# A change to a kernel

A Trainium2 kernel in raw Bass. Each change is traced through the code before it is run; then its result is given, and at the end why.

## The inputs

From the reference program:

~~~python
D_MODEL = 2048
BATCH = 1
SEQ = 256
DEPTH = 1
HEAD_DIM = 128
N_HEADS_DSA = 8
N_HEADS_MOBA = 8
KV_LATENT = 256
IDX_HEADS = 16
IDX_DIM = 64
DSA_TOPK_MAX = 256
MOBA_BLOCK = 256
MOBA_TOPK_MAX = 3
N_MEM = 256
N_HEADS_MEM = 4
D_FF = -(-8 * D_MODEL // (3 * 256)) * 256
ATTN_Q_BLOCK = 128
MOBA_Q_BLOCK = 64
DSA_WIDTH = N_HEADS_DSA * HEAD_DIM
MOBA_WIDTH = N_HEADS_MOBA * HEAD_DIM
MEM_WIDTH = N_HEADS_MEM * HEAD_DIM
SPLIT_SIZES = (DSA_WIDTH, KV_LATENT, IDX_HEADS * IDX_DIM, IDX_DIM, IDX_HEADS,
               MOBA_WIDTH, MOBA_WIDTH, MOBA_WIDTH, D_MODEL, D_MODEL)
IN_WIDTH = sum(SPLIT_SIZES)
ALPHA = (2.0 * DEPTH) ** 0.25
BETA = (8.0 * DEPTH) ** -0.25
LN_EPS = 1e-5
CHUNK = 64
Q_BLOCK = 128
N_HEADS = 4
BRANCH_W = N_HEADS * HEAD_DIM
N_BRANCH = 3
LEFT_CHUNKS = 8
BAND = (LEFT_CHUNKS + 1) * CHUNK
MAX_REL = 128
N_REL = 2 * MAX_REL + 1
QKVG_COLS = N_BRANCH * 4 * BRANCH_W
IN_COLS = QKVG_COLS + N_HEADS + N_BRANCH * D_MODEL
EPS = 1e-6
NEG = -1e30
def setup_inputs(seed=0):
    out = dict(first_inputs(seed))
    for name, value in second_inputs(seed + 1).items():
        if name != "x":
            out[name + "_2"] = value
    return out
def setup_inputs(seed=0):
    import zlib
    import numpy as np
    out = dict(_drawn_inputs(seed))
    spreads = {}
    factors = {'b_gate': 8.0,
     'kv_norm_g': 8.0,
     'idx_k_norm_g': 8.0,
     'idx_k_norm_b': 8.0,
     'norm_g_2': 7.067,
     'b_f_2': 64.0,
     'b_gate_2': 8.0,
     'qk_norm_g_2': 8.0}
    for name, (base, spread) in spreads.items():
        noise = np.random.default_rng([zlib.crc32(name.encode()), seed]).standard_normal(out[name].shape)
        drawn = base * np.exp(spread * noise) if base else spread * noise
        out[name] = __import__('jax').numpy.asarray(drawn.astype(out[name].dtype))
    for name, factor in factors.items():
        out[name] = (out[name] * factor).astype(out[name].dtype)
    return out
~~~

## The kernel

This version passes the check below. Parts that the changes do not touch are left out, as marked.

~~~python
from contextlib import ExitStack, contextmanager
import concourse.bass as bass
from concourse import mybir
F32 = mybir.dt.float32
F32R = mybir.dt.float32r
ACT = mybir.ActivationFunctionType
ALU = mybir.AluOpType
AX = mybir.AxisListType
ds = bass.ds
P = 128
S = 256
R = S // P
D = 2048
KT = D // P
HD = 128
NB = 512
GK = 2
# ... lines 18 to 20 left out
LAT, IDX_H, IDX_D = 256, 16, 64
# ... lines 22 to 30 left out
NEG = -1e30
# ... lines 32 to 34 left out
C_QDSA = 0
C_LAT = C_QDSA + H_DSA * HD
# ... lines 37 to 44 left out
KIDX_W = IDX_D + IDX_H
FIRST_W = LAT + KIDX_W
# ... lines 47 to 57 left out
class Counts:
    def __init__(self, engine, per):
        self.engine, self.per, self.local, self.loop_at = engine, per, {}, None
        self.base = {name: 1 for names in TOKENS.values() for name in names}
    def value(self, name, back=0):
        fixed = self.base.get(name, 0) + self.local.get(name, 0) - back
        if self.loop_at is None:
            return fixed
        i, key = self.loop_at
        step = self.per.get((key, name), 0)
        assert fixed > 0 or step == 0 or self.per.get("counting"), (key, name, fixed)
        return fixed + i * step if step else fixed
    def next(self, name, n=1):
        self.local[name] = self.local.get(name, 0) + n
        return self.value(name)
    def mark(self, mark, name):
        self.per[("mark", mark)] = self.value(name)
    def at(self, mark):
        return self.per.get(("mark", mark), 1)
# ... lines 77 to 94 left out
def two_blocks(nc, a, out, per):
    ctx = ExitStack()
    with ctx:
# ... lines 98 to 100 left out
        def sem(name):
            if name not in sems:
                sems[name] = ctx.enter_context(nc.semaphore("s_" + name))
            return sems[name]
# ... lines 105 to 107 left out
        x_hi = sb("x_hi", [P, KT, S], F32R)
        x_lo = sb("x_lo", [P, KT, S], F32R)
        vec_a = sb("vec_a", [P, D])
        vec_b = sb("vec_b", [P, D])
        ident = sb("ident", [P, P])
# ... lines 113 to 130 left out
        stats = sb("stats", [P, R, 4, 6])
        mv = sb("mv", [P, R, 2])
        sd = sb("sd", [P, R * 4])
        rstd = sb("rstd", [P, R * 4])
# ... lines 135 to 166 left out
        g_col = sb("g_col", [P, KT], F32)
# ... lines 168 to 172 left out
        (_, gate_b) = shared(("pad", [P, 3 * 8 * S], F32), ("gate_b", [P, R, D], F32))
        x_res = sb("x_res", [P, R, D])
# ... lines 175 to 184 left out
        x_in = gate_a
# ... lines 186 to 189 left out
        def flat(x):
            return x.rearrange("p a n -> p (a n)")
# ... lines 192 to 194 left out
        def _(sp):
            c = Counts("sp", per)
            def group(w, row, col, n=NB):
                slot = c.local.get("g", 0) + (c.base.get("g", 0))
                slot %= SLOTS
                back = c.value("g", SLOTS - 1)
                if some(back):
                    sp.wait_ge(sem("lo_done"), back)
                for at, width_, to in ((col, n, 0),) if n == NB else ((C_LAT, LAT, 0), (C_KIDX, KIDX_W, LAT)):
                    src = w[row:row + GK * P, ds(at, width_)].rearrange("(t p) n -> p t n", p=P)
                    sp.dma_start(stage[:, slot, :, to:to + width_], src).then_inc(sem(f"landed{slot}"), 16)
                c.next("g")
            def blockw(w, row, col, kts=KT, n=NB):
                for j in range(kts // GK):
                    group(w, row + j * GK * P, col, n)
# ... lines 210 to 216 stand in the diff
            for b in range(2):
                blockw(a["w_in"], 0, C_VM + b * NB)
            for gcol, wo in ((C_GA, a["w_o_dsa"]), (C_GB, a["w_o_moba"])):
                blocks(f"gate{gcol}", a["w_in"], 0, gcol, 4)
                blocks(f"up{gcol}", wo, 0, 0, 4, 8)
            blocks("w_out", a["w_out"], 0, 0, 4)
            for b in range(2):
                blockw(a["w_kv_mem"], 0, b * NB)
# ... lines 225 to 247 left out
            for b in range(4):
                sp.wait_ge(sem("tile_out1"), c.at(f"final{b}"))
                sp.dma_start(out[:, b * NB:(b + 1) * NB].rearrange("(r p) n -> p r n", p=P),
                             x_res[:, :, b * NB:(b + 1) * NB]).then_inc(sem("out"), 16)
            sp.wait_ge(sem("out"), 16 * 4)
        @block.gpsimd
        def _(pool):
            c = Counts("pool", per)
            def load(dst, src, name, **how):
# ... lines 257 to 265 stand in the diff
            load(vec_a[:, :], rows(a["b_gate"][0, :]), "vec")
# ... lines 267 to 277 stand in the diff
            pool.wait_ge(sem("pool_step"), c.next("pool_step"))
            pool.memset(strict_t[:, :], 0.0).then_inc(sem("pool_step"), 1)
            pool.wait_ge(sem("pool_step"), c.next("pool_step"))
            pool.memset(lower[:, :], 1.0).then_inc(sem("pool_step"), 1)
            pool.wait_ge(sem("pool_step"), c.next("pool_step"))
            pool.iota(bias_m[:, 0:P], pattern=[[1, P]], base=0, channel_multiplier=-1,
                      allow_small_or_imprecise_dtypes=True).then_inc(sem("pool_step"), 1)
            pool.wait_ge(sem("pool_step"), c.next("pool_step"))
            pool.iota(bias_m[:, P:CW], pattern=[[1, S]], base=-P, channel_multiplier=-1,
                      allow_small_or_imprecise_dtypes=True).then_inc(sem("pool_step"), 1)
            pool.wait_ge(sem("pool_step"), c.next("pool_step"))
            for t, (lo, hi) in enumerate(TILE_COLS):
                pool.affine_select(out=causal[:, lo:hi], in_=causal[:, lo:hi], compare_op=ALU.is_ge,
                                   fill=NEG, base=t * P, pattern=[[-1, hi - lo]], channel_multiplier=1)\
                    .then_inc(sem("pool_step"), 1)
                pool.wait_ge(sem("pool_step"), c.next("pool_step"))
                pool.affine_select(out=bias_m[:, lo:hi], in_=bias_m[:, lo:hi], compare_op=ALU.is_ge,
                                   fill=NEG, base=t * P, pattern=[[-1, hi - lo]], channel_multiplier=1)\
                    .then_inc(sem("pool_step"), 1)
                pool.wait_ge(sem("pool_step"), c.next("pool_step"))
            for t, (lo, hi) in enumerate(((0, S), (S, CW))):
                pool.affine_select(out=strict_t[:, lo:hi], in_=strict_t[:, lo:hi], compare_op=ALU.is_gt,
                                   fill=NEG, base=0, pattern=[[1, hi - lo]], channel_multiplier=-1)\
                    .then_inc(sem("pool_step"), 1)
                pool.wait_ge(sem("pool_step"), c.next("pool_step"))
            pool.affine_select(out=lower[:, :], in_=lower[:, :], compare_op=ALU.is_ge, fill=0.0,
                               base=0, pattern=[[-1, P]], channel_multiplier=1).then_inc(sem("pool_step"), 1)
            pool.wait_ge(sem("pool_step"), c.next("pool_step"))
            pool.memset(score[:, :], 0.0).then_inc(sem("const"), 1)
# ... lines 307 to 310 left out
            for edge, at in ((row[:, 0:side], side), (row[:, side + 2 * MAX_REL + 1:], side + 2 * MAX_REL)):
                pool.tensor_copy(edge, row[:, at:at + 1].to_broadcast([H_B2, side])).then_inc(sem("pool_step"), 1)
                pool.wait_ge(sem("pool_step"), c.next("pool_step"))
            load(ext, row, "ext")
            pool.wait_ge(sem("tp_free"), c.at("q_idx"))
            pool.tensor_copy(qi_st[:, :, :], qi_t[:, 0:2, :]).then_inc(sem("qi_staged"), 1)
            with c.loop(pool, "qk_m", 3) as i:
                pool.wait_ge(sem("idx_done"), c.next("idx_done", 4))
                pool.tensor_copy(qi_st[:, :, :], qi_t[:, ds(i * 2 + 2, 2), :]).then_inc(sem("qi_staged"), 1)
# ... lines 320 to 326 left out
            def stage_heads(name, n, q_src, v_src):
                with c.loop(pool, name, n) as i:
                    pool.wait_ge(sem("s_done"), i + c.at(name + "s"))
                    pool.tensor_copy(q_st[:, :], flat(q_src[:, ds(i, 1), :])).then_inc(sem("q_staged"), 1)
                    pool.wait_ge(sem("o_done"), i + c.at(name + "o"))
                    pool.tensor_copy(v_st[:, :, :], v_src[:, :, ds(i * HD, HD)]).then_inc(sem("v_staged"), 1)
            stage_heads("moba", H_MOBA, qkm_t[:, 0:H_MOBA, :], vm)
            pool.wait_ge(sem("tile_out1"), c.at("merged"))
# ... lines 335 to 337 left out
            pool.wait_ge(sem("tp_free"), c.at("fed"))
# ... lines 339 to 341 left out
            load(qk_g[:, :], a["qk_norm_g"].rearrange("n p -> p n"), "small2",
                 allow_slow_non_contiguous=True)
            load(bf_v[:, :], rows(a["b_f"]), "small2")
            load(wf[:, :, :], a["w_in_2"][:, C_F:C_F + H_B2].rearrange("(t p) n -> p t n", p=P), "small2")
            pool.memset(upto[:, :, :], 1.0).then_inc(sem("pool_step"), 1)
            pool.wait_ge(sem("pool_step"), c.next("pool_step"))
            for t in range(R):
# ... lines 349 to 359 stand in the diff
                pool.wait_ge(sem("tp_free"), c.at(f"q2_{n}"))
                pool.wait_ge(sem("tile_out1"), c.at(f"v2_{n}"))
                stage_heads(f"branch{n}", H_B2, q2_t if n < 2 else k2_t, v2)
                if n < 2:
                    pool.wait_ge(sem("tile_out1"), c.at(f"gates2_{n}"))
                    load(vec_a[:, :], rows(a["b_gate_2"][0, (n + 1) * D:(n + 2) * D]), "vec")
                if n == 0:
                    pool.wait_ge(sem("s_read"), c.at("forget"))
# ... lines 368 to 373 left out
        def _(pe):
            c = Counts("pe", per)
            mm, T = nc.tensor.matmul, nc.tensor.transpose
            def group(kt, first, last, hi, lo, n=NB):
                slot = (c.base.get("g", 0) + c.local.get("g", 0)) % SLOTS
                pe.wait_ge(sem("lo_done"), c.next("lo_done"))
                for r in range(R):
                    if first and some(c.value(f"tile_out{r}")):
                        pe.wait_ge(sem(f"tile_out{r}"), c.value(f"tile_out{r}"))
                    for t in range(GK):
                        rows = slice(r * P, (r + 1) * P)
                        for k, (x, w) in enumerate(((hi, w_hi), (hi, w_lo), (lo, w_hi))):
                            ins = mm(ps[:, ACC + r, 0:n], x[:, kt + t, rows], w[:, slot, t, 0:n],
                                     start=first and t == 0 and k == 0, stop=last and t == GK - 1 and k == 2)
                    if r == 1:
                        ins.then_inc(sem("w_used"), 1)
                    elif last:
                        ins.then_inc(sem("tile0_done"), 1)
                c.next("g")
            def weights(kts=KT, hi=x_hi, lo=x_lo, n=NB, hook=None, before=None):
                groups = kts // GK
# ... lines 395 to 412 left out
            def left(r):
                pe.wait_ge(sem(f"tile_out{r}"), c.value(f"tile_out{r}"))
# ... lines 415 to 424 left out
            def feed_weights(src, ready, **how):
                pe.wait_ge(sem("tp_free"), c.value("tp_free"))
                for t in range(2):
                    ready(t)
                    feed_batch(src, t)
                last = how.pop("hook", None)
                def before(j):
                    issued = min(j + 2, KT // 2)
                    pe.wait_ge(sem("tp_free"), c.value("tp_free", issued - j - 1))
                def after(j):
                    if j + 2 < KT // 2:
                        ready(j + 2)
                        feed_batch(src, j + 2)
# ... lines 438 to 449 stand in the diff
                    for k, (q, keys) in enumerate(pairs):
                        ins = mm(ps[:, SC, lo:hi], q[:, t * P:(t + 1) * P], keys(hi - lo),
# ... lines 452 to 464 left out
            def outputs():
                pe.wait_ge(sem("pt_ready"), c.value("pt_ready"))
                pe.wait_ge(sem("o_free"), c.value("o_free"))
                pe.wait_ge(sem("v_staged"), c.next("v_staged"))
                weigh(OT, 0, v_st[:, 0, :], v_st[:, 1, :]).then_inc(sem("o_done"), 1)
# ... lines 470 to 476 stand in the diff
            feed_weights(x_in, x_landed, n=FIRST_W)
            with c.loop(pe, "q_idx", 2):
# ... lines 479 to 482 left out
            for r in range(R):
                T(ps[:, TP, r * P:(r + 1) * P], kidx2[:, r, :], ident[:, :])
            T(ps[:, TP, S:S + P], kidx2[:, 0, :], ident[:, :]).then_inc(sem("tp_done"), 1)
# ... lines 486 to 585 left out
            with c.loop(pe, "up_b", 4):
                weights(kts=8, hi=oh, lo=ol)
            for r in range(R):
                pe.wait_ge(sem(f"tile_out{r}"), c.value(f"tile_out{r}"))
            pe.wait_ge(sem("summed"), c.at("summed1"))
            feed_weights(gate_a, lambda t: None)
            with c.loop(pe, "w_out", 3):
                weights()
            pe.wait_ge(sem("mem"), 16)
# ... lines 595 to 601 stand in the diff
                pe.wait_ge(sem(f"tile_out{r}"), c.value(f"tile_out{r}"))
            def mem_scores(h):
                pe.wait_ge(sem("s_read"), c.value("s_read", 1))
# ... lines 605 to 624 left out
                             probs_t[:, kt * S:(kt + 1) * S], start=kt == 0, stop=kt == 1)
                ins.then_inc(sem("o_done"), 1)
                c.next("o_free")
# ... lines 628 to 634 stand in the diff
                with c.loop(pe, f"ffn_in{f0}", nf if f0 else nf - 1):
                    weights()
                    weights()
                    turn(left)
                pe.wait_ge(sem("tp_free"), c.value("tp_free"))
                if nf == 4:
                    with c.loop(pe, f"ffn_out{f0}", 4):
                        weights(kts=4 * nf, hi=ff_h, lo=ff_l)
# ... lines 643 to 646 left out
            def forget_logits(j):
# ... lines 648 to 655 left out
            for n in range(3):
# ... lines 657 to 668 left out
                def forget_at(j):
# ... lines 670 to 678 left out
                            ins = mm(ps[:, AUX, 0:S], ones[:, :], aux_a[:, t * S:(t + 1) * S],
                                     start=t == 0, stop=t == 1)
                        ins.then_inc(sem("f_done"), 1)
# ... lines 682 to 688 stand in the diff
                weights(hook=forget_at)
                weights(hook=turn_raw)
                pe.wait_ge(sem("tp_free"), c.value("tp_free"))
                with c.loop(pe, f"branch{n}", 4) as i:
                    def soft(j):
                        if j == 0:
                            pe.wait_ge(sem("q_staged"), c.next("q_staged"))
                            scores([(q_st, lambda m: k2_t[:, ds(i, 1), 0:m])])
# ... lines 697 to 723 left out
            for r in range(R):
                pe.wait_ge(sem(f"tile_out{r}"), c.value(f"tile_out{r}"))
            pe.wait_ge(sem("summed"), c.at("summed2"))
# ... lines 727 to 730 left out
        def _(act):
            c = Counts("act", per)
            def split():
                g = c.value("hi")
                if isinstance(g, int) and g >= N_GROUPS:
                    return
                slot = (c.base.get("hi", 0) + c.local.get("hi", 0)) % SLOTS
                parts = 2 if isinstance(g, int) and g < KT // GK else 1
                act.wait_ge(sem(f"landed{slot}"), c.next(f"landed{slot}", 16 * parts))
                used = c.value("hi", SLOTS - 1)
                if some(used):
                    act.wait_ge(sem("w_used"), used)
                n = width(g)
                act.activation(w_hi[:, slot, :, 0:n], stage[:, slot, :, 0:n], ACT.Copy)\
# ... lines 745 to 752 stand in the diff
            def tile_done(r):
                if r == 0:
# ... lines 755 to 757 left out
            def evac(dst, func=ACT.Copy, nat_free=True, scale=None):
                for r in range(R):
# ... lines 760 to 763 left out
                    act.activation(dst(r), ps[:, ACC + r, :], func, scale=by).then_inc(sem(f"tile_out{r}"), 1)
# ... lines 765 to 783 left out
            def feed_weights(dst, scale=None, hook=None):
                for t in range(2):
                    hi_batch(dst[:, 2 * t:2 * t + 2, :], t, scale)
                def after(j):
                    if j + 2 < KT // 2:
                        hi_batch(dst[:, 2 * j + 4:2 * j + 6, :], j + 2, scale)
                    if hook:
                        hook(j)
                weights(hook=after)
# ... lines 793 to 809 left out
            for name in TOKENS["act"]:
                act.nop().then_inc(sem(name), 1)
# ... lines 812 to 839 left out
            with c.loop(act, "dsa", 4) as i:
# ... lines 841 to 844 left out
                def dsa(j):
# ... lines 846 to 856 left out
                    elif j == 5:
                        out_hi(flat(oh[:, ds(i * 2, 1), :]))
                    elif j == 6:
                        probs_out("x_done")
                    elif j == 7:
                        aux_out(aux_b, "o_done")
                        out_hi(flat(oh[:, ds(i * 2 + 1, 1), :]))
# ... lines 864 to 873 stand in the diff
            up("up_a", gate_a)
            with c.loop(act, "moba", 4) as i:
                def moba(j):
                    if j in (0, 3):
                        if j == 3:
                            out_hi(flat(oh[:, ds(i * 2, 1), :]))
# ... lines 880 to 934 left out
            for f0, nf in FFN_PARTS:
# ... lines 936 to 942 left out
                else:
                    with c.loop(act, f"ffn_out{f0}", 2):
                        for b in range(2):
                            weights(kts=4 * nf)
# ... lines 947 to 949 left out
            act.activation(wf2[:, :, 0:H_B2], wf[:, :, :], ACT.Copy).then_inc(sem("wf_hi"), 1)
            def squares(j):
# ... lines 952 to 958 stand in the diff
                    ins = act.activation(logits[:, r, :], x_res[:, r, n * NB:(n + 1) * NB], ACT.Square,
                                         accum_out=ssq[:, r * 4 + n:r * 4 + n + 1])
# ... lines 961 to 969 left out
            for n in range(3):
# ... lines 971 to 994 left out
                with c.loop(act, f"branch{n}", 4) as i:
# ... lines 996 to 1009 left out
                    def both(j):
                        (soft if n < 2 else stick)(j)
                        if j == 5:
                            c.next("o_done")
                            act.wait_ge(sem("y_ready"), c.next("y_ready"))
                            act.activation(flat(y_h[:, ds(i, 1), :]), aux_a[:, 0:S], ACT.Copy)\
# ... lines 1016 to 1026 stand in the diff
            feed_weights(x_hi)
            skip_block()
            for b in range(3):
# ... lines 1030 to 1032 left out
        def _(dve):
            c = Counts("dve", per)
            def split():
                g = c.value("lo_done")
                if isinstance(g, int) and g >= N_GROUPS:
                    return
                slot = (c.base.get("lo_done", 0) + c.local.get("lo_done", 0)) % SLOTS
                dve.wait_ge(sem("hi"), c.next("hi"))
                n = width(g)
                dve.tensor_tensor(w_lo[:, slot, :, 0:n], stage[:, slot, :, 0:n],
# ... lines 1043 to 1050 stand in the diff
            def tile_done(r):
                if r == 0:
                    dve.wait_ge(sem("tile0_done"), c.next("tile0_done"))
# ... lines 1054 to 1086 left out
            def feed_weights(hi, lo, scale=None, norm=None):
                def batch(t):
                    if norm and t % 2 == 0:
                        norm(t // 2)
                    lo_batch(hi[:, 2 * t:2 * t + 2, :], lo[:, 2 * t:2 * t + 2, :], t, scale)
                for t in range(2):
                    batch(t)
                weights(hook=lambda j: batch(j + 2) if j + 2 < KT // 2 else None)
            def inverse_root(x, n, mean, eps):
                dve.tensor_scalar(sd[:, 0:n], x, mean, eps, ALU.mult, ALU.add).then_inc(sem("var"), 1)
                dve.wait_ge(sem("root"), c.next("root"))
                dve.reciprocal(rstd[:, 0:n], sd[:, 0:n]).then_inc(sem("dve_step"), 1)
                dve.wait_ge(sem("dve_step"), c.next("dve_step"))
            def logits_in(bias, op=ALU.add):
                dve.wait_ge(sem("s_done"), c.next("s_done"))
                dve.wait_ge(sem("t_done"), c.value("t_done"))
                dve.scalar_tensor_tensor(out=logits[:, 0, 0:CW], in0=ps[:, SC, 0:CW], scalar=SCALE,
                                         in1=bias, op0=ALU.mult, op1=op).then_inc(sem("s_read"), 1)
# ... lines 1105 to 1107 left out
                ins.then_inc(sem("dve_step"), 1)
                dve.wait_ge(sem("dve_step"), c.next("dve_step"))
                dve.tensor_scalar(nmax[:, :], nmax[:, :], -1.0, None, ALU.mult).then_inc(sem("nmax"), 1)
            def normalise(tiles, x, ready=("exp_done",)):
                dve.wait_ge(sem(ready[0]), c.next(ready[0]))
                dve.reciprocal(rinv[:, :], rsum[:, :]).then_inc(sem("dve_step"), 1)
                dve.wait_ge(sem("dve_step"), c.next("dve_step"))
# ... lines 1115 to 1120 left out
            def out_lo(hi, lo):
                dve.wait_ge(sem("oh_done"), c.next("oh_done"))
                c.next("o_done")
                dve.tensor_tensor(lo, ps[:, OT, 0:S], hi.bitcast(F32), ALU.subtract).then_inc(sem("o_free"), 1)
            def gates_in(gate, vec, i, by=None):
                for r in range(R):
# ... lines 1127 to 1133 left out
                    ins.then_inc(sem(f"tile_out{r}"), 1)
                    c.next(f"tile_out{r}")
            def gated(gate, merged, i, add):
                dve.wait_ge(sem("gate_ready"), c.next("gate_ready"))
                cols = ds(i * NB, NB)
                for r in range(R):
                    tile_done(r)
                    dst = gate if add else merged
                    dve.tensor_tensor(dst[:, r, cols], ps[:, ACC + r, :], gate[:, r, cols], ALU.mult)\
                       .then_inc(sem(f"tile_out{r}"), 1)
                    c.next(f"tile_out{r}")
                if add:
                    for r in range(R):
                        dve.wait_ge(sem(f"tile_out{r}"), c.value(f"tile_out{r}"))
                        dve.tensor_tensor(merged[:, r, cols], merged[:, r, cols], gate[:, r, cols], ALU.add)\
                            .then_inc(sem("summed"), 1)
                        dve.wait_ge(sem("summed"), c.next("summed"))
            def residual(i, alpha, stat):
                cols = ds(i * NB, NB)
                for r in range(R):
                    tile_done(r)
# ... lines 1155 to 1163 stand in the diff
                    dve.bn_aggr(mv[:, r, :], flat(stats[:, r, :, :])).then_inc(sem("dve_step"), 1)
# ... lines 1165 to 1183 stand in the diff
                split()
            feed_weights(x_hi, x_lo)
            for r in range(R):
# ... lines 1187 to 1189 left out
                dve.tensor_scalar(w_idx[:, r, :], ps[:, ACC + r, LAT + IDX_D:FIRST_W],
                                  IDX_D ** -0.5 * IDX_H ** -0.5, None, ALU.mult)\
                   .then_inc(sem(f"tile_out{r}"), 1)
                dve.wait_ge(sem(f"tile_out{r}"), c.next(f"tile_out{r}"))
                dve.bn_stats(stats[:, r, 0, :], kidx2[:, r, 0:IDX_D]).then_inc(sem("dve_step"), 1)
                dve.wait_ge(sem("dve_step"), c.next("dve_step"))
                dve.bn_aggr(mv[:, r, :], stats[:, r, 0, :]).then_inc(sem("dve_step"), 1)
                dve.wait_ge(sem("dve_step"), c.next("dve_step"))
            inverse_root(mv[:, :, 1], R, 1.0, LN_EPS)
            dve.wait_ge(sem("small"), 48)
            for r in range(R):
                x = kidx2[:, r, 0:IDX_D]
                dve.scalar_tensor_tensor(out=x, in0=x, scalar=mv[:, r, 0:1], in1=ik_g[:, :],
                                         op0=ALU.subtract, op1=ALU.mult).then_inc(sem("dve_step"), 1)
                dve.wait_ge(sem("dve_step"), c.next("dve_step"))
                dve.scalar_tensor_tensor(out=x, in0=x, scalar=rstd[:, r:r + 1], in1=ik_b[:, :],
                                         op0=ALU.mult, op1=ALU.add).then_inc(sem("dve_step"), 1)
                dve.wait_ge(sem("dve_step"), c.next("dve_step"))
                ins = dve.tensor_copy(kidx2[:, r, IDX_D:2 * IDX_D], x)
            ins.then_inc(sem("nat_ready"), 1)
            for r in range(R):
                dve.tensor_tensor(aux_a[:, 0:LAT], lat_nat[:, r, :], lat_nat[:, r, :], ALU.mult)\
                    .then_inc(sem("dve_step"), 1)
                dve.wait_ge(sem("dve_step"), c.next("dve_step"))
                dve.tensor_reduce(ssq[:, r:r + 1], aux_a[:, 0:LAT], AX.X, ALU.add).then_inc(sem("dve_step"), 1)
                dve.wait_ge(sem("dve_step"), c.next("dve_step"))
# ... lines 1216 to 1237 left out
            dve.wait_ge(sem("const"), 1)
# ... lines 1239 to 1256 left out
                    dve.max(best8[:, :], score[:, lo:hi]).then_inc(sem("dve_step"), 1)
                    dve.wait_ge(sem("dve_step"), c.next("dve_step"))
                    dve.match_replace(out=score[:, lo:hi], in_to_replace=best8[:, :],
                                      in_values=score[:, lo:hi], imm_value=TAKEN).then_inc(sem("dve_step"), 1)
                    dve.wait_ge(sem("dve_step"), c.next("dve_step"))
            dve.tensor_tensor(score[:, :], score[:, :], causal[:, :], ALU.add).then_inc(sem("dve_step"), 1)
            dve.wait_ge(sem("dve_step"), c.next("dve_step"))
# ... lines 1264 to 1267 left out
                .then_inc(sem("dve_step"), 1)
            dve.wait_ge(sem("dve_step"), c.next("dve_step"))
            dve.tensor_tensor(bias_d[:, :], bias_m[:, :], score[:, :], ALU.add).then_inc(sem("dve_step"), 1)
            dve.wait_ge(sem("dve_step"), c.next("dve_step"))
            dve.wait_ge(sem("vec"), 32)
            with c.loop(dve, "dsa", 4) as i:
                def dsa(j):
                    if j == 0:
                        dve.tensor_scalar(bias_d[:, :], bias_d[:, :], 0.5, None, ALU.mult).then_inc(sem("dve_step"), 1)
                        dve.wait_ge(sem("dve_step"), c.next("dve_step"))
# ... lines 1278 to 1281 left out
                    if j == 3:
                        dve.tensor_scalar(bias_d[:, :], bias_d[:, :], 0.5, None, ALU.mult).then_inc(sem("dve_step"), 1)
                        dve.wait_ge(sem("dve_step"), c.next("dve_step"))
# ... lines 1285 to 1295 left out
            with c.loop(dve, "moba", 4) as i:
                def moba(j):
                    if j in (0, 3):
                        if j == 3:
                            out_lo(flat(oh[:, ds(i * 2, 1), :]), flat(ol[:, ds(i * 2, 1), :]))
                        dve.tensor_scalar(bias_m[:, :], bias_m[:, :], 0.5, None, ALU.mult).then_inc(sem("dve_step"), 1)
                        dve.wait_ge(sem("dve_step"), c.next("dve_step"))
# ... lines 1303 to 1317 left out
            dve.wait_ge(sem("x_res"), 16)
# ... lines 1319 to 1322 left out
            feed_weights(mem_hi, mem_lo)
            skip_block()
            heads_in(lambda t: kmem_t[:, 2 * t:2 * t + 2, :])
            def norm_in(j):
                if j == 0:
                    norm_root(64)
# ... lines 1329 to 1335 stand in the diff
            heads_in(lambda t: qmem_t[:, 2 * t:2 * t + 2, :])
            def mem_max(h):
# ... lines 1338 to 1340 left out
                dve.tensor_reduce(nmax[:, :], src, AX.X, ALU.max).then_inc(sem("dve_step"), 1)
                dve.wait_ge(sem("dve_step"), c.next("dve_step"))
                dve.tensor_scalar(nmax[:, :], nmax[:, :], -SCALE, None, ALU.mult).then_inc(sem("nmax"), 1)
# ... lines 1344 to 1350 left out
            for b in range(4):
                weights(kts=4)
                residual(b, ALPHA, True)
            norm_root(96)
# ... lines 1355 to 1361 stand in the diff
                weights()
                for r in range(R):
                    tile_done(r)
                    dve.wait_ge(sem(f"tile_out{r}"), c.value(f"tile_out{r}"))
                    if r == 0:
                        dve.wait_ge(sem("tp_done"), c.value("tp_done"))
                    dve.tensor_tensor(nat[:, r, :], ps[:, ACC + r, :], silu_g[:, r, :], ALU.mult)\
                       .then_inc(sem(f"tile_out{r}"), 1)
# ... lines 1370 to 1393 left out
            def head_norm(j):
                if n == 2 or j != 0:
                    return
                for r in range(R):
                    dve.wait_ge(sem(f"tile_out{r}"), c.value(f"tile_out{r}"))
                    dve.tensor_tensor(aux_b[:, :], nat[:, r, :], nat[:, r, :], ALU.mult).then_inc(sem("dve_step"), 1)
                    dve.wait_ge(sem("dve_step"), c.next("dve_step"))
                    dve.tensor_reduce(ssq[:, r * 4:(r + 1) * 4],
                                      aux_b[:, :].rearrange("p (h d) -> p h d", h=4), AX.X, ALU.add)\
                        .then_inc(sem("dve_step"), 1)
                    dve.wait_ge(sem("dve_step"), c.next("dve_step"))
                inverse_root(ssq[:, :], 2 * 4, 1.0 / HD, EPS)
                for r in range(R):
                    x = nat[:, r, :].rearrange("p (h d) -> p h d", h=4)
                    by = rstd[:, r * 4:(r + 1) * 4].unsqueeze(2).to_broadcast([P, 4, HD])
                    ins = dve.tensor_tensor(x, x, by, ALU.mult)
# ... lines 1410 to 1416 stand in the diff
                    dve.wait_ge(sem("dve_step"), c.next("dve_step"))
                    dve.tensor_scalar(rms[:, :], mv[:, :, 0], 1.0 / D, EPS, ALU.mult, ALU.add)\
# ... lines 1419 to 1424 left out
                def k_hook(j):
# ... lines 1426 to 1432 left out
                    if n == 0 and j == 5:
                        dve.wait_ge(sem("f_done"), c.next("f_done"))
                        for part, rest in ((0, bf_v), (1, f_a)):
                            for r in range(R):
                                z = ps[:, AUX, S + r * 8 + part * H_B2:S + r * 8 + (part + 1) * H_B2]
                                more = rest[:, :] if part == 0 else rest[:, r, :]
                                dve.scalar_tensor_tensor(out=f_a[:, r, :], in0=z, scalar=rms[:, r:r + 1], in1=more,
                                                         op0=ALU.mult, op1=ALU.add).then_inc(sem("az"), 1)
                            dve.wait_ge(sem("az"), 2 * (part + 1))
                        dve.wait_ge(sem("ln_done"), c.next("ln_done"))
                        dve.scalar_tensor_tensor(out=logf[:, :, :], in0=f_a[:, :, :], scalar=0.0, in1=f_b[:, :, :],
                                                 op0=ALU.min, op1=ALU.subtract).then_inc(sem("logf_ready"), 1)
# ... lines 1445 to 1454 left out
                                .then_inc(sem("dve_step"), 1)
                            dve.wait_ge(sem("dve_step"), c.next("dve_step"))
# ... lines 1457 to 1468 left out
                            ins.then_inc(sem("dve_step"), 1)
                            dve.wait_ge(sem("dve_step"), c.next("dve_step"))
# ... lines 1471 to 1485 left out
                        ins.then_inc(sem("dve_step"), 1)
                        dve.wait_ge(sem("dve_step"), c.next("dve_step"))
                        dve.tensor_copy(bias4[:, h, :], logits[:, 0, 0:CW]).then_inc(sem("dve_step"), 1)
                        dve.wait_ge(sem("dve_step"), c.next("dve_step"))
                        for _, hi in TILE_COLS:
                            ins = dve.memset(bias4[0:CHUNK, h, hi - CHUNK:hi], NEG)
                        ins.then_inc(sem("dve_step"), 1)
                        dve.wait_ge(sem("dve_step"), c.next("dve_step"))
# ... lines 1494 to 1501 left out
                dve.wait_ge(sem("vec"), 144 + 16 * n)
                with c.loop(dve, f"branch{n}", 4) as i:
# ... lines 1504 to 1508 left out
                    def stick(j):
                        if j == 0:
# ... lines 1511 to 1518 left out
                                .then_inc(sem("dve_step"), 1)
                            dve.wait_ge(sem("dve_step"), c.next("dve_step"))
                            dve.tensor_tensor(aux_b[:, 0:CW], aux_b[:, 0:CW], strict_t[:, :], ALU.add)\
                                .then_inc(sem("dve_step"), 1)
                            dve.wait_ge(sem("dve_step"), c.next("dve_step"))
# ... lines 1524 to 1526 left out
                            dve.tensor_tensor(logits[:, 1, 0:CW], logits[:, 1, 0:CW], strict_t[:, :],
                                              ALU.add).then_inc(sem("dve_step"), 1)
                            dve.wait_ge(sem("dve_step"), c.next("dve_step"))
                        if j == 3:
                            dve.wait_ge(sem("t_done"), c.next("t_done"))
                            dve.tensor_tensor(logits[:, 0, 0:CW], logits[:, 1, 0:CW], ps[:, PT, 0:CW],
                                              ALU.subtract).then_inc(sem("nmax"), 1)
                            c.next("pt_ready")
                    def both(j):
                        (soft if n < 2 else stick)(j)
                        if j == 5:
                            dve.wait_ge(sem("o_done"), c.next("o_done"))
                            dve.tensor_tensor(aux_a[:, 0:S], ps[:, OT, 0:S], flat(s2_t[:, ds(i, 1), :]),
                                              ALU.mult).then_inc(sem("y_ready"), 1)
# ... lines 1541 to 1593 left out
~~~

## The check

Each version is built for the chip and then run in the instruction-level simulator with its race detector on. The run must end, and the outputs must be finite and agree with the reference within bounds. A version can fail by a data race, a semaphore race, a deadlock, NaN or inf, wrong values, a read of memory that it has not written, or a refusal by the build. The simulator fills memory that was never written with NaN and refuses most reads of bytes that still belong to an earlier tile.

## Change 1, to the kernel above

~~~diff
--- before.py
+++ after.py
@@ -210,7 +210,12 @@
             def blocks(name, w, row, col, count, kts=KT):
                 with c.loop(sp, name, count) as i:
                     blockw(w, row, col + i * NB, kts)
-            blockw(a["w_in"], 0, C_LAT, n=FIRST_W)
+            for n in range(D // NB):
+                cols = slice(n * NB, (n + 1) * NB)
+                sp.dma_start(x_in[:, :, cols], a["x"][:, cols].rearrange("(r p) n -> p r n", p=P))\
+                  .then_inc(sem(f"x_in{n}"), 16)
+                for j in range(2):
+                    group(a["w_in"], (n * 2 + j) * GK * P, C_LAT, FIRST_W)
             blocks("q_idx", a["w_in"], 0, C_QIDX, 2)
             blocks("q_dsa", a["w_in"], 0, C_QDSA, 2)
             blocks("qk_m", a["w_in"], 0, C_QM, 4)
@@ -257,9 +262,10 @@
                 pool.dma_start(dst, src, **how).then_inc(sem(name), 16)
             def rows(v):
                 return v.partition_broadcast(P)
-            for n in range(D // NB):
-                cols = slice(n * NB, (n + 1) * NB)
-                load(x_in[:, :, cols], a["x"][:, cols].rearrange("(r p) n -> p r n", p=P), f"x_in{n}")
+            pool.memset(ident[:, :], 0.0).then_inc(sem("pool_step"), 1)
+            pool.wait_ge(sem("pool_step"), c.next("pool_step"))
+            pool.affine_select(out=ident[:, :], in_=ident[:, :], compare_op=ALU.not_equal, fill=1.0,
+                               base=0, pattern=[[-1, P]], channel_multiplier=1).then_inc(sem("ident"), 1)
             load(kv_g[:, :], rows(a["kv_norm_g"]), "small")
             load(ik_g[:, :], rows(a["idx_k_norm_g"]), "small")
             load(ik_b[:, :], rows(a["idx_k_norm_b"]), "small")
@@ -267,11 +273,6 @@
             load(vec_b[:, :], rows(a["b_gate"][1, :]), "vec")
             load(w_uk_st[:, :], a["w_uk"][0:HD, :], "uk")
             load(w_uv_st[:, :, :], a["w_uv"][0:LAT, :].rearrange("(t p) n -> p t n", p=P), "uv")
-            pool.memset(ident[:, :], 0.0).then_inc(sem("pool_step"), 1)
-            pool.wait_ge(sem("pool_step"), c.next("pool_step"))
-            pool.affine_select(out=ident[:, :], in_=ident[:, :], compare_op=ALU.not_equal, fill=1.0,
-                               base=0, pattern=[[-1, P]], channel_multiplier=1).then_inc(sem("pool_step"), 1)
-            pool.wait_ge(sem("pool_step"), c.next("pool_step"))
             pool.memset(ones[:, :], 1.0).then_inc(sem("pool_step"), 1)
             pool.wait_ge(sem("pool_step"), c.next("pool_step"))
             pool.memset(causal[:, :], 0.0).then_inc(sem("pool_step"), 1)
@@ -349,11 +350,26 @@
                 pool.affine_select(out=upto[:, t, :], in_=upto[:, t, :], compare_op=ALU.is_ge, fill=0.0,
                                    base=-t * P, pattern=[[1, S]], channel_multiplier=-1).then_inc(sem("pool_step"), 1)
                 pool.wait_ge(sem("pool_step"), c.next("pool_step"))
-            for n in (1, 2):
-                pool.wait_ge(sem("chunk"), c.at(f"normed{n}"))
-                load(vec_a[:, :], rows(a["ln_g"][n, :]), "vec")
-                load(vec_b[:, :], rows(a["ln_b"][n, :]), "vec")
-            pool.wait_ge(sem("chunk3"), D // NB)
+            for m in range(3):
+                pool.wait_ge(sem("norm_ready"), m + 1)
+                for n in (2, 3):
+                    cols = slice(n * NB, (n + 1) * NB)
+                    for r in range(R):
+                        x = x_res[:, r, cols]
+                        pool.scalar_tensor_tensor(out=x, in0=x, scalar=mv[:, r, 0:1], in1=vec_a[:, cols],
+                                                  op0=ALU.subtract, op1=ALU.mult).then_inc(sem("pool_step"), 1)
+                        c.next("pool_step")
+                    for r in range(R):
+                        x = x_res[:, r, cols]
+                        pool.wait_ge(sem("pool_step"), c.value("pool_step", 1 - r))
+                        ins = pool.scalar_tensor_tensor(out=x, in0=x, scalar=rstd[:, r:r + 1], in1=vec_b[:, cols],
+                                                        op0=ALU.mult, op1=ALU.add)
+                    ins.then_inc(sem("late_chunk"), 1)
+                pool.wait_ge(sem("chunk"), 2 * (m + 1))
+                pool.wait_ge(sem("late_chunk"), 2 * (m + 1))
+                if m < 2:
+                    load(vec_a[:, :], rows(a["ln_g"][m + 1, :]), "vec")
+                    load(vec_b[:, :], rows(a["ln_b"][m + 1, :]), "vec")
             load(vec_a[:, :], rows(a["b_gate_2"][0, 0:D]), "vec")
             pool.wait_ge(sem("ext"), 32)
             for n in range(3):
@@ -438,12 +454,11 @@
                     if last:
                         last(j)
                 weights(before=before, hook=after, **how)
-            def by_chunk(t):
-                if t % 2 == 0:
-                    pe.wait_ge(sem("chunk"), c.next("chunk"))
-            def by_chunk3(t):
-                if t % 2 == 0:
-                    pe.wait_ge(sem("chunk3"), t // 2 + 1)
+            def normed(m):
+                def by_chunk(t):
+                    if t % 2 == 0:
+                        pe.wait_ge(sem("chunk" if t < 4 else "late_chunk"), 2 * m + t // 2 % 2 + 1)
+                return by_chunk
             def scores(pairs):
                 pe.wait_ge(sem("s_read"), c.value("s_read"))
                 for t, (lo, hi) in enumerate(TILE_COLS):
@@ -470,7 +485,7 @@
                 c.next("o_free")
             for name in TOKENS["pe"]:
                 pe.nop().then_inc(sem(name), 1)
-            pe.wait_ge(sem("const"), 1)
+            pe.wait_ge(sem("ident"), 1)
             def x_landed(t):
                 if t % 2 == 0:
                     pe.wait_ge(sem(f"x_in{t // 2}"), 16)
@@ -595,7 +610,7 @@
             feed_weights(mem_nat, lambda t: None, hi=mem_hi, lo=mem_lo)
             turn(left)
             weights(hi=mem_hi, lo=mem_lo)
-            feed_weights(x_res, by_chunk)
+            feed_weights(x_res, normed(0))
             turn(left)
             pe.wait_ge(sem("tp_free"), c.value("tp_free"))
             for r in range(R):
@@ -628,7 +643,7 @@
             pe.wait_ge(sem("o_free"), c.value("o_free"))
             for b in range(4):
                 weights(kts=4, hi=om_h, lo=om_l)
-            feed_weights(x_res, by_chunk)
+            feed_weights(x_res, normed(1))
             weights()
             turn(left)
             for f0, nf in FFN_PARTS:
@@ -682,7 +697,7 @@
                     if j == 3:
                         turn(nat_ready if n < 2 else left)
                 if n == 0:
-                    feed_weights(x_res, by_chunk3, hook=forget_logits)
+                    feed_weights(x_res, normed(2), hook=forget_logits)
                 else:
                     weights()
                 weights(hook=turn_at_3 if n < 2 else turn_raw)
@@ -745,8 +760,10 @@
                    .then_inc(sem("hi"), 1)
                 c.next("hi")
             def weights(kts=KT, hook=None):
-                for j in range(kts // GK):
-                    split()
+                groups = kts // GK
+                for j in range(groups):
+                    for _ in range(2 if j == 0 else 0 if j == groups - 1 else 1):
+                        split()
                     c.next("w_used")
                     if hook:
                         hook(j)
@@ -864,10 +881,11 @@
                 weights(hook=dsa)
                 skip_block()
             def up(name, gate):
+                gates_in = [c.value(f"tile_out{r}") for r in range(R)]
                 with c.loop(act, name, 4) as i:
                     g = gate[:, :, ds(i * NB, NB)]
                     for r in range(R):
-                        act.wait_ge(sem(f"tile_out{r}"), c.value(f"tile_out{r}"))
+                        act.wait_ge(sem(f"tile_out{r}"), gates_in[r])
                     act.activation(g, g, ACT.Sigmoid).then_inc(sem("gate_ready"), 1)
                     weights(kts=8)
                     skip_block()
@@ -952,7 +970,7 @@
                 if j % 2 == 0:
                     return
                 n = j // 2
-                act.wait_ge(sem("chunk3"), n + 1)
+                act.wait_ge(sem("chunk" if n < 2 else "late_chunk"), 4 + n % 2 + 1)
                 if n == 0:
                     act.wait_ge(sem("t_done"), c.value("t_done"))
                 for r in range(R):
@@ -1016,11 +1034,12 @@
                                .then_inc(sem("oh_done"), 1)
                     weights(hook=both)
                     skip_block()
+                gates_in = [c.value(f"tile_out{r}") for r in range(R)]
                 with c.loop(act, f"up2_{n}", 2) as i:
                     for b in range(2):
                         g = gate2[:, :, ds((i * 2 + b) * NB, NB)]
                         for r in range(R):
-                            act.wait_ge(sem(f"tile_out{r}"), c.value(f"tile_out{r}"))
+                            act.wait_ge(sem(f"tile_out{r}"), gates_in[r])
                         act.activation(g, g, ACT.Sigmoid).then_inc(sem("gate_ready"), 1)
                         weights(kts=4)
                         skip_block()
@@ -1043,8 +1062,10 @@
                                   w_hi[:, slot, :, 0:n].bitcast(F32), ALU.subtract).then_inc(sem("lo_done"), 1)
                 c.next("lo_done")
             def weights(kts=KT, hook=None):
-                for j in range(kts // GK):
-                    split()
+                groups = kts // GK
+                for j in range(groups):
+                    for _ in range(2 if j == 0 else 0 if j == groups - 1 else 1):
+                        split()
                     c.next("w_used")
                     if hook:
                         hook(j)
@@ -1155,9 +1176,10 @@
                     x = x_res[:, r, cols]
                     dve.scalar_tensor_tensor(out=x, in0=x, scalar=alpha, in1=ps[:, ACC + r, :],
                                              op0=ALU.mult, op1=ALU.add).then_inc(sem(f"tile_out{r}"), 1)
-                    dve.wait_ge(sem(f"tile_out{r}"), c.next(f"tile_out{r}"))
+                    c.next(f"tile_out{r}")
                     if stat:
-                        dve.bn_stats(flat(stats[:, r, ds(i, 1), :]), x).then_inc(sem("dve_step"), 1)
+                        dve.wait_ge(sem(f"tile_out{r}"), c.value(f"tile_out{r}"))
+                        dve.bn_stats(flat(stats[:, r, ds(i, 1), :]), x_res[:, r, cols]).then_inc(sem("dve_step"), 1)
                         dve.wait_ge(sem("dve_step"), c.next("dve_step"))
             def norm_root(vecs):
                 for r in range(R):
@@ -1165,19 +1187,22 @@
                     dve.wait_ge(sem("dve_step"), c.next("dve_step"))
                 dve.wait_ge(sem("vec"), vecs)
                 inverse_root(mv[:, :, 1], R, 1.0, LN_EPS)
-            def norm_chunk(n, name="chunk"):
+                dve.nop().then_inc(sem("norm_ready"), 1)
+            def norm_chunk(n):
+                if n >= 2:
+                    return
                 cols = slice(n * NB, (n + 1) * NB)
                 for r in range(R):
                     x = x_res[:, r, cols]
                     dve.scalar_tensor_tensor(out=x, in0=x, scalar=mv[:, r, 0:1], in1=vec_a[:, cols],
                                              op0=ALU.subtract, op1=ALU.mult).then_inc(sem("dve_step"), 1)
-                    dve.wait_ge(sem("dve_step"), c.next("dve_step"))
+                    c.next("dve_step")
                 for r in range(R):
                     x = x_res[:, r, cols]
+                    dve.wait_ge(sem("dve_step"), c.value("dve_step", 1 - r))
                     ins = dve.scalar_tensor_tensor(out=x, in0=x, scalar=rstd[:, r:r + 1], in1=vec_b[:, cols],
                                                    op0=ALU.mult, op1=ALU.add)
-                ins.then_inc(sem(name), 1)
-                c.next(name)
+                ins.then_inc(sem("chunk"), 1)
             for name in TOKENS["dve"]:
                 dve.nop().then_inc(sem(name), 1)
             for _ in range(AHEAD):
@@ -1329,7 +1354,6 @@
                 if 1 <= j <= 4:
                     norm_chunk(j - 1)
             weights(hook=norm_in)
-            c.mark("normed1", "chunk")
             skip_block()
             feed_weights(x_hi, x_lo)
             skip_block()
@@ -1355,7 +1379,6 @@
             def hidden(i, feeding=False):
                 if feeding:
                     feed_weights(x_hi, x_lo, norm=norm_chunk)
-                    c.mark("normed2", "chunk")
                 else:
                     weights()
                 skip_block()
@@ -1410,7 +1433,7 @@
                 ins.then_inc(sem("nat_ready"), 1)
             for n in range(3):
                 if n == 0:
-                    feed_weights(x_hi, x_lo, g_col, lambda k: norm_chunk(k, "chunk3"))
+                    feed_weights(x_hi, x_lo, g_col, norm_chunk)
                     dve.wait_ge(sem("squares"), 8)
                     dve.tensor_reduce(mv[:, :, 0], ssq[:, :].rearrange("p (r n) -> p r n", r=R), AX.X, ALU.add)\
                        .then_inc(sem("dve_step"), 1)
~~~

### Trace

1. Hunks in order.
- sp: `x_in` (= `gate_a`) loads move to sp, interleaved with the eight FIRST_W groups; `x_in{n}`, `landed`, `stage`.
- pool start: x loads removed; `ident` built first with its own semaphore.
- pool late: the two "normed" reloads become a three-trip loop that normalises columns 1024 to 2047 of `x_res`; `norm_ready`, `late_chunk`, `pool_step`, `vec_a`, `vec_b`, `mv`, `rstd`.
- PE: `normed(m)` replaces `by_chunk`/`by_chunk3` at three feeds; first wait is `ident` rather than `const`.
- act: `weights` splits 2 at j=0 and 0 at the last j; `up`, `up2_` use fixed `gates_in`; `squares` waits change.
- dve: same split change; `residual` waits only with `stat`; `norm_root` raises `norm_ready`; `norm_chunk` does n<2; marks and "chunk3" dropped.

2. sp loads. For n=0..3, j=0..1 the row is (n*2+j)*256: 0, 256, ..., 1792, the same eight groups as blockw(KT=16, GK=2). Each call also splits into the C_LAT and C_KIDX parts, matching act's `16 * parts` with parts 2 for g < 8. Can x_in3, now queued after groups 0 to 5, be blocked by what it feeds? Group g waits on `lo_done` of g-SLOTS+1. SLOTS is left out; try 2. Group 5 needs lo_done 4, meaning split 3, which needs `w_used` 2, meaning PE group 1. That needs batches 0, 1, 2 fed: x_in0 and x_in1, queued after group 1. Closed; a larger SLOTS only loosens it. The load is a plain copy, legal on SP.

3. `ident`. memset, wait, `affine_select(...).then_inc(sem("ident"), 1)`. Both its `pool_step` increment and its `c.next` went, so later counts stay consistent. The next `ones` memset does not touch ident. PE waits `ident` 1 before its transposes. Does PE now lack order with `ones` and `lower`? The printed PE use of `ones` is in the forget code at n=0, long after `dve.wait_ge(sem("const"), 1)` before dsa, and PE has by then waited on dve results. These constants must survive from initialisation to use, so a buffer written between the two cannot share their bytes. Closed on the printed lines.

4. Split counts. groups=8: 2+1*6+0=8. groups=4: 2+1+1+0. groups=2 (kts=4): 2+0. No printed call has one group, where 2 would be wrong. Totals per block hold, so `slot`, loop steps and the N_GROUPS return keep their sequence; groups are still split in order.

5. Can the extra split deadlock? Split g needs `w_used` of g-SLOTS+1. AHEAD is left out; take SLOTS-1. At hook index j the last split is group j+AHEAD+1 of the block, so it needs PE group j finished before act's hook(j). In a feed, PE group j needs batch j. Act did batches 0 and 1 before j=0, and hook(j-1) did batch j+1. So at j=0 PE group 0 uses batch 0; at j=3 batch 3, done in hook(1); at j=6 batch 6, done in hook(4); at j=7 there is no split. Closed for feeds.

6. Attention blocks. PE group j follows PE hook(j-1), so the new cycle would need PE hook(j-1) to wait for act or dve hook(j). Printed pairs: PE `soft` j=0 issues scores; dve `stick` j=3 takes `t_done` and gives `nmax`; `both` j=5 takes `o_done` and y_ready; dsa hooks 5 to 7 consume outputs. None of these runs backwards, but much of the hooks is left out. A residual risk remains. Across blocks, PE's first group waits on `tile_out`, given by the evacuation that precedes the next `weights` on act and dve. In `up`, `gate_ready` is raised before `weights`. Closed there.

7. `gates_in`. Captured before the loop, it covers all earlier tile_out increments, among them those of the gate blocks sigmoid reads. Sigmoid i touches columns i only; `gated` i reads and writes the same columns after `gate_ready` i. So i=1 need not wait for `gated` 0. `gate_ready` rises only on act, so running ahead satisfies greater-equal waits properly.

8. Norm handoff. `norm_root` waits `vec`, then `inverse_root`, which ends in a wait on the reciprocal's `dve_step`. Then comes `dve.nop().then_inc(sem("norm_ready"), 1)`. The Trainium skill's PSUM page warns that a nop's increment does not signal completion of earlier work. Here mv (waited after `bn_aggr`), rstd, vec and x_res (waited tile_out, then `bn_stats`) are all explicitly waited on before the nop, so the warning does not bite.

9. Pool arithmetic. m=0, n=2: two ops raise pool_step to v+1, v+2; r=0 waits v+1, r=1 waits v+2. The second op reads what the first wrote only after that wait. The increment sits on r=1 alone; the GPSIMD page says each core works its share instruction after instruction and completion needs all eight, so r=1's completion covers r=0. All operands are SBUF, which satisfies Pool's ban on PSUM; the [P,1] scalars start at the same partition as x. No page forbids this op on Pool, nor names it, so a small builder risk stays.

10. Counts. Per m, `chunk` and `late_chunk` each gain 2. PE at t=0,2: chunk 2m+1, 2m+2; t=4,6: late_chunk 2m+1, 2m+2. m=2 gives 5 and 6, and `squares` n=0..3 waits 5, 6, 5, 6. Pool reloads vec after both reach 2(m+1). vec: 32, then the hidden load making 64, then 96 and 128, then b_gate_2 at 144, which meets `norm_root(64)`, `norm_root(96)` and `144 + 16 * n`.

11. Does dve touch x_res, mv or rstd before Pool is done? The next `residual` follows `tile_done`, after PE tiles that followed `late_chunk`. The next `bn_aggr` follows that. At m=2 the mv overwrite waits `squares` 8, which act reaches after late_chunk 6; rstd's later writes follow. Closed.

12. `norm_chunk` on dve: two increments, then waits value-1 and value: exact. Hook calls with n=2,3 return. `residual` without stat in the FFN parts: the next read of the same columns is in a later FFN part. PE's later groups wait on that tile_out and dve then waits on PE's tile, so the order is transitive. `bn_stats` waits directly.

13. Pool's place. It reaches m=0 after "fed", where it formerly waited for normed1. What dve needs from Pool to reach norm_ready 1, 2, 3 comes from work that Pool issues ahead of the pass that waits for it: vec 64, 96, 128, the `x_res` and `mem` loads before m=0, and, through PE, `late_chunk` of the earlier passes before m=1 and m=2. No cycle.

14. Weighing. No certain fault appears. The riskiest new access is Pool's in-place update of `x_res`, closed by `norm_ready` before it and `normed(m)` on `late_chunk` after it. The remaining doubts are a hang from the deeper split against unseen hooks, then builder acceptance. The forecast is a pass.

Verdict before the run: it passes the check (chance of passing: 77 in 100).

### Result

The version was refused by the build.

~~~text
ValueError: I-1781: Engine Pool is invalid for TensorScalarPtr instruction. Must be DVE. A scalar_tensor_tensor runs only on the Vector engine (DVE), and the compiler refuses the program. Use nc.vector.scalar_tensor_tensor
  line 1610, in kernel: lay_out(bacc.Bacc("TRN2", target_bir_lowering=False, num_devices=1), shapes, per)
  line 1603, in lay_out: two_blocks(nc, a, out, per)
  line 258, in two_blocks: @block.gpsimd
  line 359, in _: pool.scalar_tensor_tensor(out=x, in0=x, scalar=mv[:, r, 0:1], in1=vec_a[:, cols],
~~~

## Trying a fix

The build refuses `pool.scalar_tensor_tensor(...)` at line 359: the instruction behind it, TensorScalarPtr, must run on DVE. Change 1 set this off when it moved columns 1024 to 2047 of `x_res` to Pool and copied the arithmetic of `norm_chunk` with it. The message stops at the subtract and multiply, but the multiply and add below it is the same call and would be refused next. No other printed Pool line uses it. A repair has to keep the late columns on Pool and compute the same four operations with an instruction Pool has. The Trainium skill's GPSIMD page has `tensor_tensor` there. The mean and `rstd` can enter as broadcast tensors, which avoids pointer scalars altogether; moving the work back to `dve` would undo the change.

~~~diff
--- before.py
+++ after.py
@@ -355,15 +355,12 @@
                 for n in (2, 3):
                     cols = slice(n * NB, (n + 1) * NB)
-                    for r in range(R):
-                        x = x_res[:, r, cols]
-                        pool.scalar_tensor_tensor(out=x, in0=x, scalar=mv[:, r, 0:1], in1=vec_a[:, cols],
-                                                  op0=ALU.subtract, op1=ALU.mult).then_inc(sem("pool_step"), 1)
-                        c.next("pool_step")
-                    for r in range(R):
-                        x = x_res[:, r, cols]
-                        pool.wait_ge(sem("pool_step"), c.value("pool_step", 1 - r))
-                        ins = pool.scalar_tensor_tensor(out=x, in0=x, scalar=rstd[:, r:r + 1], in1=vec_b[:, cols],
-                                                        op0=ALU.mult, op1=ALU.add)
-                    ins.then_inc(sem("late_chunk"), 1)
+                    x = x_res[:, :, cols]
+                    for by, op in ((mv[:, :, 0].unsqueeze(2), ALU.subtract),
+                                   (vec_a[:, cols].unsqueeze(1), ALU.mult),
+                                   (rstd[:, 0:R].unsqueeze(2), ALU.mult)):
+                        pool.tensor_tensor(x, x, by.to_broadcast([P, R, NB]), op).then_inc(sem("pool_step"), 1)
+                        pool.wait_ge(sem("pool_step"), c.next("pool_step"))
+                    pool.tensor_tensor(x, x, vec_b[:, cols].unsqueeze(1).to_broadcast([P, R, NB]), ALU.add)\
+                        .then_inc(sem("late_chunk"), 1)
                 pool.wait_ge(sem("chunk"), 2 * (m + 1))
                 pool.wait_ge(sem("late_chunk"), 2 * (m + 1))
~~~

Both refused calls are gone. The four operations keep their order, so the fp32 values should match. Three `pool_step` increments per chunk each have their own `c.next` and wait, and `late_chunk` still gains 2 per `m`, so the waits for 1 to 6 hold. New risks are the middle-dimension `unsqueeze(1)` broadcast, which no printed line uses, and Pool's acceptance of subtract. Beyond the build, the untested handoffs and the deeper split remain, against partly unseen hooks. Chance of passing: 76 in 100.

The patched version passed the check.

The run confirms that the builder accepts the broadcast `tensor_tensor` calls on Pool and that the outputs hold; the patched version was not run on a chip. The patch cures the fault for the check and keeps columns 1024 to 2047 on Pool. It gives up two fused operations per row, and the staggered waits on the two rows, for four steps over both. The other hunks passed together, so none is proven alone.

## Why change 1 failed

The rule that decides the case is the builder's: a `scalar_tensor_tensor` runs only on the Vector engine. The refusal turns on instruction and engine alone, so no order of events matters. Before the change every printed `scalar_tensor_tensor` was on `dve`, and this normalisation stood in `norm_chunk`, on the engine that the rule demands.

On a chip. The build refuses this version, so no program exists and nothing reaches a chip.

The trace in hindsight. Step 9 went wrong. It reached the right lines and asked whether Pool may issue them, then left the matter as "a small builder risk", after checking PSUM access and start partitions and finding no page that forbids the op there. The code gave a warning: every `scalar_tensor_tensor` printed before the change was on `dve`, while Pool's printed compute was `memset`, `iota`, `affine_select` and `tensor_copy`. The Trainium skill's Vector engine page also lists `scalar_tensor_tensor` among the instructions whose start partitions the back end compares, and its GPSIMD page uses `TENSOR_TENSOR` as its example of elementwise arithmetic on Pool. Together these made the instruction's legality the leading suspicion. Step 14 ranked that doubt behind a hang from the deeper split and wrongly forecast a pass; no hang appeared in the patched version, which keeps that split. Step 10's `chunk` and `late_chunk` values hold.

To carry over. When a change moves arithmetic from the Vector engine to Pool, check each instruction name for that engine as well as its operands. A `scalar_tensor_tensor` cannot move, whereas the same arithmetic written as `tensor_tensor` calls with broadcast operands was accepted.
